# A change to a kernel

A Trainium2 kernel in raw Bass for eight cores. Each change is traced through the code before it is run; then its result is given, and at the end why.

## The inputs

From the reference program:

~~~python
D_MODEL = 2048
BATCH = 1
SEQ = 8192
DEPTH = 2
DEC_BATCH = 16
DEC_SEQ = 16
PAST_LEN = 1024
CHUNK = 64
N_MIXERS = 2
N_ATTN_LAYERS = (DEPTH + 1) // 2
N_CONV_LAYERS = DEPTH // 2
HEAD_DIM = 64
N_HEADS = D_MODEL // HEAD_DIM
N_KV_HEADS = 8
GROUP = N_HEADS // N_KV_HEADS
ATTN_WIDTH = N_HEADS * HEAD_DIM
KV_WIDTH = N_KV_HEADS * HEAD_DIM
WINDOW = 128
WIN_CHUNKS = WINDOW // CHUNK
ROT_DIM = HEAD_DIM // 4
ROPE_THETA = 500000.0
CONV_WIDTH = 31
CONV_CH = D_MODEL
LN_EPS = 1e-5
DEEPNORM_ALPHA = (2.0 * DEPTH) ** 0.25
DEEPNORM_BETA = (8.0 * DEPTH) ** -0.25
def setup_inputs(seed: int = 0) -> dict:
    key = jax.random.key(seed)
    ks = jax.random.split(key, 20)
    f32 = jnp.float32
    wc = min(WINDOW, PAST_LEN)
    nrm = lambda k, shape, s: jax.random.normal(k, shape, f32) * s
    return {
        'x_prompt': nrm(ks[0], (BATCH, SEQ, D_MODEL), 1.0),
        'x_sample': nrm(ks[1], (DEC_BATCH, DEC_SEQ, D_MODEL), 1.0),
        'cache_k': nrm(ks[2], (N_ATTN_LAYERS, DEC_BATCH, wc, N_KV_HEADS, HEAD_DIM), 1.0),
        'cache_v': nrm(ks[3], (N_ATTN_LAYERS, DEC_BATCH, wc, N_KV_HEADS, HEAD_DIM), 1.0),
        'state_conv': nrm(ks[4], (N_CONV_LAYERS, DEC_BATCH, CONV_WIDTH - 1, CONV_CH), 0.5),
        'attn_w_in': nrm(ks[5], (N_ATTN_LAYERS, D_MODEL, 2 * ATTN_WIDTH + 2 * KV_WIDTH), D_MODEL ** -0.5),
        'attn_sink': nrm(ks[6], (N_ATTN_LAYERS, N_HEADS), 0.5),
        'attn_w_out': nrm(ks[7], (N_ATTN_LAYERS, ATTN_WIDTH, D_MODEL), DEEPNORM_BETA * ATTN_WIDTH ** -0.5),
        'conv_w_in': nrm(ks[8], (N_CONV_LAYERS, D_MODEL, 3 * CONV_CH), D_MODEL ** -0.5),
        'conv_w_dw': nrm(ks[9], (N_CONV_LAYERS, CONV_WIDTH, CONV_CH), CONV_WIDTH ** -0.5),
        'conv_b_dw': nrm(ks[10], (N_CONV_LAYERS, CONV_CH), 0.02),
        'conv_ln_g': 1.0 + nrm(ks[11], (N_CONV_LAYERS, CONV_CH), 0.02),
        'conv_ln_b': nrm(ks[12], (N_CONV_LAYERS, CONV_CH), 0.02),
        'conv_w_out': nrm(ks[13], (N_CONV_LAYERS, CONV_CH, D_MODEL), DEEPNORM_BETA * CONV_CH ** -0.5),
        'post_ln_g': 1.0 + nrm(ks[14], (DEPTH, D_MODEL), 0.02),
        'post_ln_b': nrm(ks[15], (DEPTH, D_MODEL), 0.02),
    }
~~~

## The kernel

This version passes the check below. Parts that the changes do not touch are left out, as marked.

~~~python
import numpy as np
import concourse.bass as bass
import concourse.mybir as mybir
from concourse.bass_utils import run_bass_kernel_spmd
from contextlib import ExitStack
F32 = mybir.dt.float32
BF = mybir.dt.bfloat16
AF = mybir.ActivationFunctionType
OP = mybir.AluOpType
NCORES = 8
ALPHA = float((2.0 * 2) ** 0.25)
EPS = 1e-5
NEG = -30000.0
NSLOT = 1280
NU = 288
NC = 280
NE = 7
GATE_BLOCKS = ((128, 512), (640, 512), (1152, 128))
W_ORDER = (4, 5, 6, 0, 7, 1, 8, 2, 9, 3)
RANGES = ((0, 92), (92, 92), (184, 88))
TILES_C = [(i, i * 128 - 128, 128) for i in range(1, 10)]
TILES_E = [(0, 0), (0, 1), (1, 0), (1, 1), None, (2, 0), (2, 1), (3, 0), (3, 1)]
def conv_order(ct):
    if ct < 2:
        return [(p, r) for r in range(3) for p in "abg"]
    c = [("c", 4 * (ct - 2) + b) for b in range(4)]
    if ct == 15:
        d = [("c", 56 + b) for b in range(4)]
        return [("a", 0), ("b", 0), c[0], ("a", 1), ("b", 1), c[1], ("a", 2), c[2], ("b", 2), c[3],
                ("g", 0), d[0], ("g", 1), d[1], ("g", 2), d[2], d[3]]
    return [("a", 0), ("b", 0), c[0], ("g", 0), ("a", 1), c[1], ("b", 1), ("g", 1), c[2], ("a", 2), ("b", 2), c[3],
            ("g", 2)]
def attn_items():
    items = []
    for jj in range(4):
        for j in range(2, 19):
            if j % 2 == 0:
                i1, i2 = j // 2 - 1, j // 2
            else:
                i1, i2 = (j - 1) // 2, (j - 3) // 2
            items.append(("p", i1, i2, j, jj, 64, 64 * j - 128))
        for b in range(2):
            items.append(("s", b, 9, 19 + b, jj, 16, 1024 + 64 + 32 * b))
    return items
# ... lines 45 to 48 left out
    def flush(n):
        batch = pending[:n]
        ev.append(("flush", num["f"], num["e"], batch))
        num["f"] += 1
        for entry in batch:
            num["e"] += 1
            done[entry[:3]] = num["e"]
        del pending[:n]
    def tok(kind, j, i):
        ev.append(("tok", num["c"], num["t"], kind, j, i, num["r"]))
        num["c"] += 1
        num["t"] += 1
        if kind != "v":
            pending.append((kind, j, i, num["r"]))
            num["r"] += 1
            if len(pending) == 3:
                flush(2)
    def ready(k):
        kind, _, _, j, jj, _, _ = items[k]
        return k < len(items) and ("q", jj, j // 2 if kind == "p" else 9) in done
    def score():
        ev.append(("score", num["ns"]))
        num["ns"] += 1
    def attend(n, queries):
        for _ in range(n):
            k = num["nv"]
            if k == len(items) or not ready(k):
                return
            if num["ns"] == k:
                score()
            if num["ns"] == k + 1 < len(items) and ready(k + 1):
                score()
            ev.append(("value", k, queries and k % 2 == 1))
            num["nv"] += 1
# ... lines 83 to 113 left out
def build_nc():
    nc = bass.Bass("TRN2", target_bir_lowering=False)
    pe, act, dve, pool, sp = nc.tensor, nc.scalar, nc.vector, nc.gpsimd, nc.sync
    def din(name, shape):
        return nc.dram_tensor(name, list(shape), F32, kind="ExternalInput").ap()
    def dout(name, shape):
        return nc.dram_tensor(name, list(shape), F32, kind="ExternalOutput").ap()
# ... lines 121 to 139 left out
    plgd = din("plg", [2, 128, 2048])
    plbd = din("plb", [2, 128, 2048])
    identd = din("ident", [128, 128])
    y_p = dout("y_p", [1024, 2048])
    y_s = dout("y_s", [2, 16, 2048])
# ... lines 145 to 150 left out
    x1s = nc.dram_tensor("x1s", [1152, 2048], F32, kind="Internal").ap()
    us = [nc.dram_tensor("us%d" % i, [128, 4, 288], BF, kind="Internal").ap() for i in range(2)]
    cs = [nc.dram_tensor("cs%d" % i, [4, 128, 280], BF, kind="Internal").ap() for i in range(2)]
    top = {"at": 16512}
    def sb(name, shape, dt, at=None):
        size = int(np.prod(shape[1:])) * (4 if dt == F32 else 2)
        size = (size + 31) // 32 * 32
        if at is None:
            at = top["at"]
            top["at"] = at + size
        return nc.alloc_sbuf_tensor_at(name, list(shape), dt, offset=at), at + size
    B1, _ = sb("B1", [128, 16, NSLOT], BF)
    B2, _ = sb("B2", [128, 16, 1152], BF)
    Wc = [sb("W%d" % i, [128, 16, 512], BF)[0] for i in range(3)]
    identb, _ = sb("identb", [128, 128], BF)
    ident32, _ = sb("ident32", [128, 128], F32)
    onesb, _ = sb("onesb", [128, 64], BF)
    pmask, _ = sb("pmask", [128, 4, 128], F32)
    cmask, _ = sb("cmask", [128, 32], BF)
    cosT, _ = sb("cosT", [128, 10, 8], F32)
    sinT, _ = sb("sinT", [128, 10, 8], F32)
    kmA, _ = sb("kmAs", [128, 24], F32)
    kmB, _ = sb("kmBs", [128, 24], F32)
    hv, _ = sb("hvs", [128, 1], F32)
    esk, _ = sb("esk", [128, 16], F32)
    epst, _ = sb("epst", [128, 1], F32)
    bpoly, _ = sb("bpolys", [128, 64], F32)
    clg, _ = sb("clgs", [128, 16], F32)
    clb, _ = sb("clbs", [128, 16], F32)
    base = top["at"]
    oB1, oB2, oW = 16512, 16512 + 40960, 16512 + 40960 + 36864
    TOP = 229368 // 32 * 32
# ... lines 183 to 246 left out
    stT, _ = sb("stT", [128, 16, 64], BF, p)
    hs, p = sb("hs", [128, 16, 32], BF, p)
# ... lines 249 to 285 left out
    Wk = [Wk0[:, i, :] for i in range(5)] + [Wk6[:, i, :] for i in range(3)] + [Wk9[:, i, :] for i in range(8)]
# ... lines 287 to 289 left out
    lnGe, p = sb("lnGe", [128, 2048], F32, oW)
    mr4 = []
    for i in range(3):
        t, p = sb("mr4_%d" % i, [128, NC], F32, p)
        mr4.append(t)
    mr4.append(mr3)
    assert p <= oW + 12288
    lnBe, p = sb("lnBe", [128, 2048], F32, pe0)
    x32e = []
    for i in range(3):
        ut_at = p
        t, p = sb("x32e_%d" % i, [128, 2048], F32, p)
        x32e.append(t)
    ut_sb, _ = sb("ut_sb", [64, 2048], F32, ut_at)
    stte, p = sb("stte", [128, 4, 6], F32, p)
    mve, p = sb("mve", [128, 2], F32, p)
    sde, p = sb("sde", [128, 1], F32, p)
    rstde, p = sb("rstde", [128, 1], F32, p)
    assert p <= TOP - 12288
    def ps(es, name, shape, dt):
        return es.enter_context(nc.psum_tensor(name, list(shape), dt))
    with ExitStack() as es:
        psA = [ps(es, "psA%d" % i, [128, 512], F32) for i in range(2)]
        psQ = ps(es, "psQ", [128, 1024], BF)
        pS = [ps(es, "pS%d" % i, [128, 512], F32) for i in range(3)]
        pOD = [ps(es, "pOD%d" % i, [128, 512], F32) for i in range(2)]
    with ExitStack() as es:
# ... lines 317 to 334 left out
        pE = [ps(es, "pE%d" % i, [128, 512], F32) for i in range(4)]
        pR = [ps(es, "pR%d" % i, [128, 512], F32) for i in range(4)]
    def sem(name):
        return nc.alloc_semaphore(name=name)
    const_ld, lnc_ld, lne_ld, v_ld, st_ld, wp_ld = (
        sem(x) for x in ("const_ld", "lnc_ld", "lne_ld", "vc_ld", "st_ld", "wp_ld"))
# ... lines 341 to 346 left out
    xe_ld = [sem("xe_ld%d" % i) for i in range(3)]
# ... lines 348 to 350 left out
    y_st = [sem("y_st%d" % i) for i in range(3)]
# ... lines 352 to 364 left out
        sem(x) for x in ("den_dve", "rcp_dve", "ln_act", "rcp_act", "og_dve", "att_pool"))
    yc_pe, zc_dve, stc_dve, sdc_act, nc_dve = (sem(x) for x in ("yc_pe", "zc_dve", "stc_dve", "sdc_act", "normc_dve"))
    ye_pe, ze_dve, ste_dve, sde_act, ne_dve = (sem(x) for x in ("ye_pe", "ze_dve", "ste_dve", "sde_act", "norme_dve"))
    x1b_act, x1T_pe, x1T_act = sem("x1b_act"), sem("x1T_pe"), sem("x1T_act")
    stT_pe, stT_dve = sem("stT_pe"), sem("stT_dve")
    a_pe, b_pe, g_pe, sig_act, sg_act, u_dve, fix_pool = (
        sem(x) for x in ("a_pe", "b_pe", "g_pe", "sig_act", "sg_act", "u_dve", "fix_pool"))
    e_pool, conv_pe, c_act, s1_dve, s2_dve = (sem(x) for x in ("e_pool", "conv_pe", "c_act", "s1_dve", "s2_dve"))
    sum_pe, m2_act, var_dve, sdv_act, r_dve, mr_dve = (
        sem(x) for x in ("sum_pe", "m2_act", "var_dve", "sdv_act", "r_dve", "mr_dve"))
    zm_dve, zs_dve, sw_act, h_pool = (sem(x) for x in ("zm_dve", "zs_dve", "sw_act", "h_pool"))
    rp_act, sce_act, ne_pool = sem("rp_act"), sem("sce_act"), sem("norme_pool")
    ut_pe, ut_act = sem("ut_pe"), sem("ut_act")
    EV, EVAC = stage_a()
    ITEMS = attn_items()
    NI = len(ITEMS)
    FLUSH_OF = {p[3]: e[1] for e in EV if e[0] == "flush" for p in e[3] if p[0] != "c"}
    N_FLUSH = sum(e[0] == "flush" for e in EV)
    FREE, AFTER, g = {}, {}, 0
    for e in EV:
        if e[0] == "tok":
            FREE[e[1]] = (vtail_dve, e[5] - 7) if e[3] == "v" and e[5] >= 8 else (proj_act, e[2] + 1)
            g = e[1] + 1
        elif e[0] == "gate":
            FREE[e[1]] = (gt_dve, e[2] + 1)
            g = e[1] + 1
        elif e[0] == "end":
            AFTER[e[1]] = g
    def phases(ap, n):
        return ap[:, 0:4 * n].rearrange("p (s t) -> p s t", s=4)
    def xe_loaded(n):
        return 16 * (n // 3 + 1) + (16 if n % 3 == 1 and n >= 4 else 0)
    def sync_engine():
        for dst, src in ((ident32[:], identd), (cosT[:].rearrange("p a b -> p (a b)"), cosd),
                         (sinT[:].rearrange("p a b -> p (a b)"), sind), (kmA[:], kmAd), (kmB[:], kmBd),
                         (hv[:], hvd), (esk[:], sinkd), (bpoly[:], bpolyd), (clg[:], clgd), (clb[:], clbd)):
            sp.dma_start(out=dst, in_=src).then_inc(const_ld, 16)
        sp.wait_ge(rot_dve, 9)
        sp.dma_start(out=nk_p[0:64, :], in_=t32[0][64:128, :]).then_inc(kv_st, 16)
        sp.wait_ge(rot_dve, 10)
        sp.dma_start(out=nk_p[64:128, :], in_=t32[1][0:64, :]).then_inc(kv_st, 16)
        for b in range(2):
            sp.dma_start(out=nk_s[b, 112:128, :], in_=t32[1][64 + 32 * b:80 + 32 * b, :]).then_inc(kv_st, 16)
        sp.wait_ge(vtail_dve, 1)
        sp.dma_start(out=nv_p[0:64, :], in_=t32[0][64:128, :]).then_inc(kv_st, 16)
        sp.wait_ge(vtail_dve, 2)
        sp.dma_start(out=nv_p[64:128, :], in_=t32[1][0:64, :]).then_inc(kv_st, 16)
# ... lines 412 to 418 left out
        sp.wait_ge(kv_st, 128)
        sp.dma_start(out=lnGc[:], in_=plgd[0]).then_inc(lnc_ld, 16)
        sp.dma_start(out=lnBc[:], in_=plbd[0]).then_inc(lnc_ld, 16)
        def load_xc(n):
            i = TILES_C[n][0]
            sp.dma_start(out=x32c[n % 3][:], in_=xcat[i * 128:(i + 1) * 128, :]).then_inc(xc_ld[n % 3], 16)
        for n in range(3):
            load_xc(n)
        for n in range(9):
            sp.wait_ge(nc_dve, n + 1)
            sp.dma_start(out=x1s[n * 128:(n + 1) * 128, :], in_=x32c[n % 3][:]).then_inc(x1_st[n % 3], 16)
            if n + 3 < 9:
                sp.wait_ge(x1b_act, n + 1)
                sp.wait_ge(x1_st[n % 3], 16 * (n // 3 + 1))
                load_xc(n + 3)
        def results_back(ct):
            for b in range(4):
                sp.wait_ge(c_act, 4 * ct + b + 1)
                if ct >= 2 and b == 0:
                    sp.wait_ge(c_ld[ct % 2], 64 * (ct // 2))
                sp.dma_start(out=cs[ct % 2][b], in_=cst[b][:]).then_inc(c_st[b], 16)
            for b in range(4):
                sp.wait_ge(c_st[b], 16 * (ct + 1))
                sp.dma_start(out=Cn[32 * b:32 * b + 32, ct, :, :],
                             in_=cs[ct % 2][b].rearrange("(s c) t -> c s t", s=4)).then_inc(c_ld[ct % 2], 16)
# ... lines 444 to 451 left out
                             in_=Ust[ct % 2][32 * b:32 * b + 32, :, :]).then_inc(us_st[ct % 2], 16)
            sp.wait_ge(us_st[ct % 2], 64 * (ct // 2 + 1))
            if ct >= 3:
                sp.wait_ge(conv_pe, 4 * (ct - 2))
            sp.dma_start(out=Up[ct % 3][:], in_=us[ct % 2]).then_inc(up_ld[ct % 3], 16)
            if ct >= 1:
                results_back(ct - 1)
        results_back(15)
        sp.wait_ge(g_pe, 48)
        sp.dma_start(out=lnGe[:], in_=plgd[1]).then_inc(lne_ld, 16)
        def load_xe(n):
            if TILES_E[n] is None:
                sp.dma_start(out=x32e[n % 3][0:16, :], in_=x1s[1088:1104, :]).then_inc(xe_ld[n % 3], 16)
                sp.dma_start(out=x32e[n % 3][16:32, :], in_=x1s[1120:1136, :]).then_inc(xe_ld[n % 3], 16)
            else:
                s, half = TILES_E[n]
                r0 = 64 + s + 512 * half
                sp.dma_start(out=x32e[n % 3][:], in_=x1s[r0:r0 + 509:4, :]).then_inc(xe_ld[n % 3], 16)
        def store_y(n):
            if n < 8:
                sp.wait_ge(ne_pool, n + 1)
            else:
                sp.wait_ge(ne_dve, 1)
            if TILES_E[n] is None:
                sp.dma_start(out=y_s[0], in_=x32e[n % 3][0:16, :]).then_inc(y_st[n % 3], 16)
                sp.dma_start(out=y_s[1], in_=x32e[n % 3][16:32, :]).then_inc(y_st[n % 3], 16)
            else:
                s, half = TILES_E[n]
                r0 = s + 512 * half
                sp.dma_start(out=y_p[r0:r0 + 509:4, :], in_=x32e[n % 3][:]).then_inc(y_st[n % 3], 16)
        sp.wait_ge(conv_pe, 64)
        load_xe(0)
        sp.wait_ge(sum_pe, 4)
        load_xe(1)
        sp.dma_start(out=lnBe[:], in_=plbd[1]).then_inc(lne_ld, 16)
        sp.wait_ge(ut_act, 1)
        for s in range(4):
            t0 = 1 if s < 2 else 0
            r0 = 4 * t0 + s - 2
            sp.dma_start(out=nc_p[r0:30:4, :], in_=ut_sb[16 * s + t0:16 * s + 8, :]).then_inc(ut_st, 16)
            for b in range(2):
                sp.dma_start(out=nc_s[b, 14 + s:30:4, :], in_=ut_sb[16 * s + 8 + 4 * b:16 * s + 12 + 4 * b, :]
                             ).then_inc(ut_st, 16)
        sp.wait_ge(ut_st, 192)
        load_xe(2)
        for n in range(9):
            store_y(n)
            if n + 3 < 9:
                sp.wait_ge(y_st[n % 3], xe_loaded(n))
                load_xe(n + 3)
        sp.wait_ge(kv_st, 128)
        sp.wait_ge(cache_st, 96)
        sp.wait_ge(ut_st, 192)
        for i in range(3):
            sp.wait_ge(y_st[i], xe_loaded(6 + i))
    def pe_project(n, out, lhsT, rhs, done_sem):
        for kk in range(16):
            ins = pe.matmul(out, lhsT=lhsT(kk), rhs=rhs(kk), start=(kk == 0), stop=(kk == 15))
        ins.then_inc(done_sem, 1)
    def tensor_engine():
        pe.wait_ge(const_dve, 1)
        def group(c, blk, lhsT, rhs, cols=512):
            first = c in (0, AFTER[0], AFTER[1], AFTER[2], AFTER[3], AFTER[4], AFTER[5], AFTER[6], AFTER[7], AFTER[8])
            if first:
                pe.wait_ge(wa_ld[blk % 3], 16 * (blk // 3 + 1))
            if c >= 2:
                pe.wait_ge(*FREE[c - 2])
            for kk in range(16):
                if first and kk == 8:
                    pe.wait_ge(wb_ld[blk % 3], 16 * (blk // 3 + 1))
                ins = pe.matmul(psA[c % 2][:, 0:cols], lhsT=lhsT(kk), rhs=rhs(kk), start=(kk == 0), stop=(kk == 15))
            ins.then_inc(proj_pe, 1)
# ... lines 524 to 600 left out
        def x1_transposes(n):
            pe.wait_ge(x1b_act, n + 1)
            if n >= 1:
                pe.wait_ge(x1T_act, n)
            for kk in range(16):
                ins = pe.transpose(out=pT[:, kk * 128:(kk + 1) * 128], in_=x1b[:, kk * 128:(kk + 1) * 128],
                                   identity=identb[:])
            ins.then_inc(x1T_pe, 1)
        g = 0
        for n, (i, c0, m) in enumerate(TILES_C):
            for cg in range(4):
                if n == 0:
                    pe.wait_ge(wo_ld[cg], 16)
                if g >= 6:
                    pe.wait_ge(zc_dve, g - 5)
                W = Wo[cg]
# ... lines 617 to 624 left out
        def project(ct, part, r):
            it = 3 * ct + r
            p, made, free, col = pp[part]
            t0, n = RANGES[r]
            if it >= 2:
                pe.wait_ge(free, it - 1)
            for kk in range(16):
                ins = pe.matmul(phases(p[it % 2], n), lhsT=cw[ct % 2][:, kk, col * 128:(col + 1) * 128],
                                rhs=x1T[:, kk, :, t0:t0 + n], start=(kk == 0), stop=(kk == 15))
            ins.then_inc(made, 1)
        def depthwise(k):
            ct, b = k // 4, k % 4
            if b == 0:
                pe.wait_ge(up_ld[ct % 3], 16 * (ct // 3 + 1))
            pe.wait_ge(e_pool, k + 1)
            if k >= 2:
                pe.wait_ge(s1_dve, k - 1)
            for j in range(9):
                ins = pe.matmul(pc[k % 2][:, 0:NC], lhsT=E4[k % NE][:, 4 * (8 - j):4 * (8 - j) + 4, :],
                                rhs=Up[ct % 3][:, b, j:j + NC], start=(j == 0), stop=(j == 8))
            ins.then_inc(conv_pe, 1)
# ... lines 646 to 668 left out
        pe.wait_ge(s2_dve, 65)
        pe.wait_ge(sg_act, 48)
        for s in range(4):
            pe.matmul(pst[s][0][:, 0:NC], lhsT=pmask[:, s, :], rhs=S1[:], start=True, stop=True)
            pe.matmul(pst[s][1][:, 0:NC], lhsT=pmask[:, s, :], rhs=S2[:], start=True, stop=True).then_inc(sum_pe, 1)
        pe.wait_ge(mr_dve, 2)
        for ct in range(16):
            ins = pe.transpose(out=pU[:, ct * 128:(ct + 1) * 128], in_=utail[:, ct, :], identity=ident32[:])
        ins.then_inc(ut_pe, 1)
        pe.wait_ge(mr_dve, 4)
        for n, tile in enumerate(TILES_E):
            m = 32 if tile is None else 128
            for cg in range(4):
                if n >= 1:
                    pe.wait_ge(ze_dve, 4 * (n - 1) + cg + 1)
                for kk in range(16):
                    if n == 0 and cg == 0 and kk in (0, 5, 8, 11, 14):
                        pe.wait_ge(co_ld[(0, 5, 8, 11, 14).index(kk)], 16)
                    if cg == 0 and kk % 4 == 0:
                        pe.wait_ge(h_pool, 4 * n + (kk // 4 + 1 if tile is not None else 4))
                    if tile is None:
                        h = hs[:, kk, :]
                    else:
                        s, half = tile
                        h = G4[:, kk, s, 8 + 128 * half:136 + 128 * half]
                    ins = pe.matmul(pE[cg][0:m, :], lhsT=h, rhs=Wk[kk][:, cg * 512:(cg + 1) * 512],
                                    start=(kk == 0), stop=(kk == 15))
                ins.then_inc(ye_pe, 1)
    def scalar_engine():
        act.wait_ge(const_ld, 160)
        act.activation(out=esk[:], in_=esk[:], func=AF.Exp).then_inc(esk_act, 1)
        act.wait_ge(esk_act, 1)
        act.activation(out=esk[:], in_=esk[:], func=AF.Copy, scale=2.0).then_inc(esk_act, 1)
        divided = 0
        for ev in EV:
            if ev[0] == "x" and ev[1] % 2 == 0:
                p = ev[1]
                act.wait_ge(xT_pe, p + 1)
                act.activation(out=B1[:, :, p * 128:(p + 1) * 128], in_=psT[:].rearrange("p (k n) -> p k n", k=16),
                               func=AF.Copy).then_inc(xT_act, 1)
            elif ev[0] == "tok":
                _, c, t, kind, j, i, r = ev
                act.wait_ge(proj_pe, c + 1)
                if kind == "v":
                    act.activation(out=V[:, i, :], in_=psA[c % 2][:], func=AF.Copy).then_inc(proj_act, 1)
                else:
                    if r >= 2:
                        act.wait_ge(q16_pool, r - 1)
                    if kind == "q":
                        act.wait_ge(kv_st, 128)
                    act.activation(out=t32[r % 2][:], in_=psA[c % 2][:], func=AF.Copy).then_inc(proj_act, 1)
            elif ev[0] == "gate":
                _, c, m, j, g, c0, n = ev
                act.wait_ge(proj_pe, c + 1)
                if m >= 1:
                    act.wait_ge(gt_dve, m)
                act.activation(out=tg[:, 0:n], in_=psA[c % 2][:, 0:n], func=AF.Tanh, scale=0.5).then_inc(gt_act, 1)
            elif ev[0] == "score":
                k = ev[1]
                _, _, _, bcol, jj, nq, _ = ITEMS[k]
                n4 = 4 * nq
                for h in range(2):
# ... lines 731 to 736 left out
                    act.activation(out=P2[k % 2][:, h * n4:(h + 1) * n4], in_=pS[u % 3][:, 256:256 + n4], func=AF.Exp,
                                   bias=kmB[:, bcol:bcol + 1], scale=0.125).then_inc(P_act, 1)
            elif ev[0] == "value" and ev[2]:
                k = ev[1]
                n4 = 4 * ITEMS[k][5]
                act.wait_ge(den_dve, k + 1)
                act.wait_ge(og_dve, k)
                act.activation(out=rD[:, 0:n4], in_=Dsb[:, 0:n4], func=AF.Ln).then_inc(ln_act, 1)
                divided += 1
                act.wait_ge(ln_act, divided)
                act.activation(out=rD[:, 0:n4], in_=rD[:, 0:n4], func=AF.Exp, scale=-1.0).then_inc(rcp_act, 1)
        def x1_cast(n):
            act.wait_ge(nc_dve, n + 1)
            if n >= 1:
                act.wait_ge(x1T_pe, n)
            act.activation(out=x1b[:], in_=x32c[n % 3][:], func=AF.Copy).then_inc(x1b_act, 1)
        def x1_deviation(n):
            act.wait_ge(stc_dve, 4 * n + 2)
            act.activation(out=sdc[:], in_=mvc[:, 1:2], func=AF.Sqrt, bias=epst[:], scale=1.0).then_inc(sdc_act, 1)
        def x1_evac(n):
            pv = pT[:].rearrange("p (k t s) -> p k s t", k=16, s=4)
            act.wait_ge(x1T_pe, n + 1)
            if n == 0:
                act.activation(out=x1T[:, :, :, 0:24], in_=pv[:, :, :, 8:32], func=AF.Copy).then_inc(x1T_act, 1)
            elif n < 8:
                t0 = 24 + 32 * (n - 1)
                act.activation(out=x1T[:, :, :, t0:t0 + 32], in_=pv, func=AF.Copy).then_inc(x1T_act, 1)
            else:
                act.activation(out=x1T[:, :, :, 248:264], in_=pv[:, :, :, 0:16], func=AF.Copy)
                act.activation(out=x1T[:, :, :, 264:268], in_=pv[:, :, :, 16:20], func=AF.Copy)
                act.activation(out=x1T[:, :, :, 268:272], in_=pv[:, :, :, 24:28], func=AF.Copy).then_inc(x1T_act, 1)
        for n in range(8):
            x1_deviation(n)
# ... lines 770 to 772 left out
        def half_tanh(ct, r):
            it = 3 * ct + r
            n = 4 * RANGES[r][1]
            act.wait_ge(b_pe, it + 1)
            if it >= 2:
                act.wait_ge(u_dve, it - 1)
            act.activation(out=sig[it % 2][:, 0:n], in_=pb[it % 2][:, 0:n], func=AF.Tanh, scale=0.5).then_inc(sig_act, 1)
        def gate(ct, r):
            it = 3 * ct + r
            t0, n = RANGES[r]
            act.wait_ge(g_pe, it + 1)
            act.activation(out=G4[:, ct, :, t0:t0 + n], in_=phases(pg[it % 2], n), func=AF.Silu).then_inc(sg_act, 1)
        def depthwise_out(k):
            act.wait_ge(conv_pe, k + 1)
            if k >= 4:
                act.wait_ge(c_st[k % 4], 16 * (k // 4))
            act.activation(out=cst[k % 4][:], in_=pc[k % 2][:, 0:NC], func=AF.Identity, bias=bpoly[:, k:k + 1], scale=1.0)
            if k >= 2:
                act.wait_ge(s2_dve, k)
            act.activation(out=sq[k % 2][:], in_=pc[k % 2][:, 0:NC], func=AF.Square, bias=bpoly[:, k:k + 1],
                           scale=1.0).then_inc(c_act, 1)
        for ct in range(16):
            for part, r in conv_order(ct):
# ... lines 796 to 807 left out
        def squared_mean(s):
            act.wait_ge(sum_pe, s + 1)
            act.activation(out=m2[s][:], in_=pst[s][0][:, 0:NC], func=AF.Square, scale=1.0 / 2048).then_inc(m2_act, 1)
        def swish(n):
            for q in range(4):
                act.wait_ge(zs_dve, 4 * n + (4 if TILES_E[n] is None else q + 1))
                w = 64 if TILES_E[n] is None else 128
                for ct in range(4 * q, 4 * q + 4):
                    ins = act.activation(out=zt[n % 2][:, ct, 0:w], in_=zt[n % 2][:, ct, 0:w], func=AF.Silu,
                                         bias=clb[:, ct:ct + 1], scale=clg[:, ct:ct + 1])
                ins.then_inc(sw_act, 1)
        def deviation(s):
            act.wait_ge(var_dve, s + 1)
            act.activation(out=m2[s][:], in_=r4[s][:], func=AF.Sqrt, bias=epst[:], scale=1.0).then_inc(sdv_act, 1)
        def y_deviation(n):
            m = 32 if TILES_E[n] is None else 128
            act.wait_ge(ste_dve, 4 * n + 2)
            act.activation(out=sde[0:m, :], in_=mve[0:m, 1:2], func=AF.Sqrt, bias=epst[0:m, :],
                           scale=1.0).then_inc(sde_act, 1)
        squared_mean(0)
        for s in range(1, 4):
            squared_mean(s)
            deviation(s - 1)
        deviation(3)
        swish(0)
        act.wait_ge(ut_pe, 1)
        act.activation(out=ut_sb[:], in_=pU[:], func=AF.Copy, scale=0.5).then_inc(ut_act, 1)
        act.wait_ge(ut_act, 1)
        for s in range(4):
            act.wait_ge(mr_dve, s + 1)
            act.activation(out=pR[s][:, 0:256], in_=r4[s][:, 0:256], func=AF.Copy)
            act.activation(out=pR[s][:, 256:512], in_=mr4[s][:, 0:256], func=AF.Copy).then_inc(rp_act, 1)
        swish(1)
        for n in range(9):
            y_deviation(n)
            if n + 2 < 9:
                swish(n + 2)
            if n < 8:
                m = 32 if TILES_E[n] is None else 128
                act.wait_ge(ste_dve, 4 * n + 4)
                act.activation(out=x32e[n % 3][0:m, :], in_=x32e[n % 3][0:m, :], func=AF.Copy,
                               scale=rstde[0:m, 0:1]).then_inc(sce_act, 1)
    def vector_tail(n, m, banks, zb, lnG, lnB, stt, mv, sd, rstd, made, xld, xld_at, ln_ld, z_dve, st_dve,
                    sd_act, norm_dve, used):
        for cg in range(4):
            dve.wait_ge(made, 4 * n + cg + 1)
            if cg == 0:
                dve.wait_ge(xld, xld_at)
                if n >= 1:
                    dve.wait_ge(st_dve, 4 * n)
            cs = slice(cg * 512, (cg + 1) * 512)
            dve.scalar_tensor_tensor(out=zb[0:m, cs], in0=zb[0:m, cs], scalar=ALPHA, in1=banks[cg][0:m, :],
                                     op0=OP.mult, op1=OP.add).then_inc(z_dve, 1)
            dve.wait_ge(z_dve, 4 * n + cg + 1)
            ins = dve.bn_stats(out=stt[0:m, cg, :], in_=zb[0:m, cs])
        ins.then_inc(st_dve, 1)
        dve.wait_ge(st_dve, 4 * n + 1)
        dve.bn_aggr(out=mv[0:m, :], in_=stt[0:m, :, :].rearrange("p a b -> p (a b)")).then_inc(st_dve, 1)
        dve.wait_ge(st_dve, 4 * n + 2)
        if n == 0:
            dve.wait_ge(ln_ld, 32)
        dve.scalar_tensor_tensor(out=zb[0:m, :], in0=zb[0:m, :], scalar=mv[0:m, 0:1], in1=lnG[0:m, :],
                                 op0=OP.subtract, op1=OP.mult).then_inc(st_dve, 1)
        dve.wait_ge(sd_act, n + 1)
        if used is not None and n >= 1:
            dve.wait_ge(used, n)
        dve.reciprocal(out=rstd[0:m, :], in_=sd[0:m, :]).then_inc(st_dve, 1)
        if used is not None and n < 8:
            return
        dve.wait_ge(st_dve, 4 * n + 4)
        dve.scalar_tensor_tensor(out=zb[0:m, :], in0=zb[0:m, :], scalar=rstd[0:m, 0:1], in1=lnB[0:m, :],
                                 op0=OP.mult, op1=OP.add).then_inc(norm_dve, 1)
    def vector_engine():
        dve.wait_ge(const_ld, 160)
        dve.tensor_copy(out=identb[:], in_=ident32[:])
        for s in range(4):
            dve.memset(pmask[:, s, :], 0.0)
            dve.tensor_scalar(out=cmask[32 * s:32 * s + 32, :], in0=ident32[32 * s:32 * s + 32, 32 * s:32 * s + 32],
# ... lines 886 to 894 left out
        for ev in EV:
# ... lines 896 to 900 left out
            elif ev[0] == "tok":
# ... lines 902 to 917 left out
                dve.tensor_tensor(out=rv[2], in0=x2, in1=cb, op=OP.mult)
                dve.tensor_tensor(out=rv[3], in0=x1, in1=sn, op=OP.mult).then_inc(rot1_dve, 1)
                dve.wait_ge(rot1_dve, r + 1)
                dve.tensor_tensor(out=x1, in0=rv[0], in1=rv[1], op=OP.subtract)
                dve.tensor_tensor(out=x2, in0=rv[2], in1=rv[3], op=OP.add).then_inc(rot_dve, 1)
            elif ev[0] == "flush":
                _, f, e, batch = ev
# ... lines 925 to 934 left out
            elif ev[0] == "gate":
# ... lines 936 to 939 left out
                dve.scalar_tensor_tensor(out=SG[j % 2][:, g, c0 - 128:c0 - 128 + n], in0=tg[:, 0:n], scalar=1.0,
                                         in1=psA[c % 2][:, 0:n], op0=OP.add, op1=OP.mult).then_inc(gt_dve, 1)
            elif ev[0] == "value":
                k = ev[1]
# ... lines 944 to 949 left out
                dve.tensor_tensor(out=Dsb[:, 0:n4].rearrange("p (g q) -> p g q", g=4),
                                  in0=pOD[k % 2][:, 256:256 + n4].rearrange("p (g q) -> p g q", g=4), in1=esb,
                                  op=OP.add).then_inc(den_dve, 1)
                if ev[2]:
                    on_act += 1
                    dve.wait_ge(rcp_act, on_act)
                else:
                    on_dve += 1
                    dve.wait_ge(den_dve, k + 1)
                    if k >= 1:
                        dve.wait_ge(og_dve, k)
                    dve.reciprocal(out=rD[:, 0:n4], in_=Dsb[:, 0:n4]).then_inc(rcp_dve, 1)
                    dve.wait_ge(rcp_dve, on_dve)
                if k >= 2:
                    dve.wait_ge(att_pool, k - 1)
                dve.tensor_tensor(out=og[k % 2][:, 0:n4], in0=pOD[k % 2][:, 0:n4], in1=rD[:, 0:n4],
                                  op=OP.mult).then_inc(og_dve, 1)
        for n, (i, c0, m) in enumerate(TILES_C):
            vector_tail(n, m, [pC[(4 * n + cg) % 6] for cg in range(4)], x32c[n % 3], lnGc, lnBc, sttc, mvc, sdc,
                        rstdc, yc_pe, xc_ld[n % 3], 16 * (n // 3 + 1), lnc_ld, zc_dve, stc_dve, sdc_act, nc_dve, None)
        def gated(ct, r):
# ... lines 971 to 973 left out
            U = Ust[ct % 2]
# ... lines 975 to 988 left out
        def sums(k):
            dve.wait_ge(c_act, k + 1)
            if k >= 1:
                dve.wait_ge(s2_dve, k + 1)
            dve.scalar_tensor_tensor(out=S1[:], in0=pc[k % 2][:, 0:NC], scalar=bpoly[:, k:k + 1], in1=S1[:],
                                     op0=OP.add, op1=OP.add).then_inc(s1_dve, 1)
            dve.tensor_tensor(out=S2[:], in0=S2[:], in1=sq[k % 2][:], op=OP.add).then_inc(s2_dve, 1)
        for ct in range(16):
            for part, r in conv_order(ct):
                if part == "b":
                    if ct == 0 and r == 2:
                        dve.wait_ge(stT_pe, 1)
                        dve.tensor_scalar(out=stT[:].rearrange("p c n -> p (c n)"), in0=pT[:, 0:1024], scalar1=2.0,
                                          scalar2=None, op0=OP.mult).then_inc(stT_dve, 1)
                        dve.memset(S1[:], 0.0)
                        dve.memset(S2[:], 0.0).then_inc(s2_dve, 1)
# ... lines 1005 to 1011 left out
        def variance(s):
            dve.wait_ge(m2_act, s + 1)
            dve.scalar_tensor_tensor(out=r4[s][:], in0=pst[s][1][:, 0:NC], scalar=1.0 / 2048, in1=m2[s][:],
                                     op0=OP.mult, op1=OP.subtract).then_inc(var_dve, 1)
        def statistics(s):
            dve.wait_ge(sdv_act, s + 1)
            dve.reciprocal(out=r4[s][:], in_=m2[s][:]).then_inc(r_dve, 1)
            dve.wait_ge(r_dve, s + 1)
            dve.scalar_tensor_tensor(out=mr4[s][:], in0=pst[s][0][:, 0:NC], scalar=1.0 / 2048, in1=r4[s][:],
                                     op0=OP.mult, op1=OP.mult).then_inc(mr_dve, 1)
        def scaled(n):
            z = zt[n % 2]
            if n >= 2:
                dve.wait_ge(h_pool, 4 * (n - 1))
            if TILES_E[n] is None:
                for s in range(4):
                    dve.tensor_tensor(out=z[:, :, 16 * s:16 * s + 16], in0=Cn[:, :, s, 264:280],
                                      in1=r4[s][:, 264:280].unsqueeze(1).broadcast_to([128, 16, 16]),
                                      op=OP.mult).then_inc(zm_dve, 1)
                dve.wait_ge(zm_dve, 4 * (n + 1))
                for s in range(4):
                    dve.tensor_tensor(out=z[:, :, 16 * s:16 * s + 16], in0=z[:, :, 16 * s:16 * s + 16],
                                      in1=mr4[s][:, 264:280].unsqueeze(1).broadcast_to([128, 16, 16]),
                                      op=OP.subtract).then_inc(zs_dve, 1)
                return
            s, half = TILES_E[n]
            fs = slice(128 * half, 128 * half + 128)
            for q in range(4):
                cs = slice(4 * q, 4 * q + 4)
                if n == 0:
                    dve.wait_ge(c_ld[0], 64 * (2 * q + 2))
                    dve.wait_ge(c_ld[1], 64 * (2 * q + 2))
                if n == 0:
                    r, mr = r4[s][:, fs], mr4[s][:, fs]
                else:
                    r, mr = pR[s][:, fs], pR[s][:, 256 + 128 * half:384 + 128 * half]
                    dve.wait_ge(rp_act, s + 1)
                dve.tensor_tensor(out=z[:, cs, :], in0=Cn[:, cs, s, fs], in1=r.unsqueeze(1).broadcast_to([128, 4, 128]),
                                  op=OP.mult).then_inc(zm_dve, 1)
                dve.wait_ge(zm_dve, 4 * n + q + 1)
                dve.tensor_tensor(out=z[:, cs, :], in0=z[:, cs, :], in1=mr.unsqueeze(1).broadcast_to([128, 4, 128]),
                                  op=OP.subtract).then_inc(zs_dve, 1)
        dve.wait_ge(s2_dve, 65)
        variance(0)
        variance(1)
        statistics(0)
        dve.wait_ge(mr_dve, 1)
        scaled(0)
        variance(2)
        variance(3)
        for s in range(1, 4):
            statistics(s)
        dve.wait_ge(mr_dve, 4)
        scaled(1)
        for n, tile in enumerate(TILES_E):
            if n + 2 < 9:
                scaled(n + 2)
            vector_tail(n, 32 if tile is None else 128, pE, x32e[n % 3], lnGe, lnBe, stte,
                        mve, sde, rstde, ye_pe, xe_ld[n % 3], xe_loaded(n), lne_ld, ze_dve, ste_dve, sde_act, ne_dve, sce_act)
    def load_wa(wb, half):
        c0 = W_ORDER[wb] * 512
        pool.dma_start(out=Wc[wb % 3][:, 8 * half:8 * half + 8, :],
                       in_=wina[1024 * half:1024 * half + 1024, c0:c0 + 512].rearrange("(k p) n -> p k n", p=128)
                       ).then_inc((wa_ld, wb_ld)[half][wb % 3], 16)
    def load_cw(ct):
        pool.dma_start(out=cw[ct % 2][:], in_=cwin[:, ct * 384:(ct + 1) * 384].rearrange("(k p) n -> p k n", p=128)
                       ).then_inc(cw_ld[ct % 2], 16)
    def load_cout(k, dst, k0, k1):
        pool.dma_start(out=dst, in_=cwout[k0 * 128:k1 * 128, :].rearrange("(k p) n -> p k n", p=128)
                       ).then_inc(co_ld[k], 16)
    def gpsimd_engine():
        def load_xb(p):
            pool.dma_start(out=xb16[p % 3][:], in_=xcat[p * 128:(p + 1) * 128, :]).then_inc(xb_ld[p % 3], 16)
        def load_wo(cg):
            pool.dma_start(out=Wo[cg][:], in_=waout[:, cg * 512:(cg + 1) * 512].rearrange("(k p) n -> p k n", p=128)
                           ).then_inc(wo_ld[cg], 16)
        load_xb(0)
        load_wa(0, 0)
# ... lines 1090 to 1092 left out
        for ev in EV:
# ... lines 1094 to 1109 left out
            elif ev[0] == "value":
# ... lines 1111 to 1114 left out
                pool.tensor_tensor(out=B2[:, jj * 4:(jj + 1) * 4, qc0:qc0 + nq],
                                   in0=og[k % 2][:, 0:4 * nq].rearrange("p (g q) -> p g q", g=4),
                                   in1=SG[jj % 2][:, :, qc0:qc0 + nq], op=OP.mult).then_inc(att_pool, 1)
            elif ev[0] == "end":
                b = ev[1]
# ... lines 1120 to 1138 left out
        def bands(ct):
            for k in range(4 * ct, 4 * ct + 4):
                if k >= NE:
                    pool.wait_ge(conv_pe, k - NE + 1)
                pool.tensor_tensor(out=E4[k % NE][:], in0=cmask[:].unsqueeze(1).broadcast_to([128, 36, 32]),
                                   in1=wpoly[:, k, :].unsqueeze(2).broadcast_to([128, 36, 32]),
                                   op=OP.mult).then_inc(e_pool, 1)
        pool.wait_ge(const_dve, 2)
        pool.wait_ge(wp_ld, 16)
# ... lines 1148 to 1151 left out
        for ct in range(16):
            U = Ust[ct % 2]
# ... lines 1154 to 1159 left out
            pool.tensor_scalar(out=U[:, :, 0:8], in0=U[:, :, 0:8], scalar1=hv[:, 0:1], scalar2=1.0, op0=OP.mult,
                               op1=OP.mult).then_inc(fix_pool, 1)
            if ct < 15:
                pool.wait_ge(g_pe, 3 * ct + 3)
# ... lines 1164 to 1178 left out
        def gate_out(n):
            z = zt[n % 2]
            for q in range(4):
                if TILES_E[n] is None:
                    pool.wait_ge(sw_act, 4 * n + 4)
                    h = G4[:, :, q, 264:272].rearrange("p c (b t) -> p c b t", b=2)
                    out = hs[:].rearrange("p c (b t s) -> p c b t s", b=2, s=4)[:, :, :, :, q]
                    zq = z[:, :, 16 * q:16 * q + 16].rearrange("p c (b t) -> p c b t", t=4)[:, :, 0:4:3, :]
                else:
                    s, half = TILES_E[n]
                    pool.wait_ge(sw_act, 4 * n + q + 1)
                    out = h = G4[:, 4 * q:4 * q + 4, s, 8 + 128 * half:136 + 128 * half]
                    zq = z[:, 4 * q:4 * q + 4, :]
                pool.tensor_tensor(out=out, in0=zq, in1=h, op=OP.mult).then_inc(h_pool, 1)
        gate_out(0)
        gate_out(1)
        for n in range(8):
            if n + 2 < 9:
                gate_out(n + 2)
            m = 32 if TILES_E[n] is None else 128
            pool.wait_ge(sce_act, n + 1)
            pool.tensor_tensor(out=x32e[n % 3][0:m, :], in0=x32e[n % 3][0:m, :], in1=lnBe[0:m, :],
                               op=OP.add).then_inc(ne_pool, 1)
    sync_engine()
    tensor_engine()
    scalar_engine()
    vector_engine()
    gpsimd_engine()
    return nc
def _perm_q():
    perm = np.zeros(2048, dtype=np.int64)
    for j in range(4):
        for g in range(4):
            for half in range(2):
                for d in range(64):
                    perm[(j * 4 + g) * 128 + half * 64 + d] = ((2 * j + half) * 4 + g) * 64 + d
    return perm
_NC_CACHE = {}
def kernel(x_prompt, x_sample, cache_k, cache_v, state_conv, attn_w_in, attn_sink, attn_w_out,
# ... lines 1218 to 1246 left out
    bpoly = np.ascontiguousarray(np.tile(np.asarray(conv_b_dw, f)[0].reshape(64, 32).T, (4, 1)))
# ... lines 1248 to 1307 left out
    R = res.results
# ... lines 1309 to 1319 left out
~~~

## The check

Each version is built for the chip and then run in the instruction-level simulator with its race detector on. The run must end, and the outputs must be finite and agree with the reference within bounds. A version can fail by a data race, a semaphore race, a deadlock, NaN or inf, wrong values, a read of memory that it has not written, or a refusal by the build. The simulator fills memory that was never written with NaN and refuses most reads of bytes that still belong to an earlier tile. The race detector takes semaphore waits and drains, with what follows from them, as order. Queue order serves between TensorE's matmuls and transposes, except in the row-tile case below; on another engine it does not order a compute instruction's write after an earlier compute instruction's read, whatever the distance. It also counts as data races, when nothing orders them, two engines on one PSUM bank and 32-partition quadrant, reads included; two matmuls from different row tiles of one tiling mode into one bank and quadrant; and two Pool instructions in which different Q7 cores both read or both write the same 16 partitions, the cores being counted from each operand's start partition. A wait on an engine's compute instruction covers its earlier compute instructions. Most reads of SBUF or PSUM bytes last written under another tensor's name are refused, padding included.

## Change 1, to the kernel above

~~~diff
--- before.py
+++ after.py
@@ -165,6 +165,7 @@
     identb, _ = sb("identb", [128, 128], BF)
     ident32, _ = sb("ident32", [128, 128], F32)
     onesb, _ = sb("onesb", [128, 64], BF)
+    oPM = top["at"]
     pmask, _ = sb("pmask", [128, 4, 128], F32)
     cmask, _ = sb("cmask", [128, 32], BF)
     cosT, _ = sb("cosT", [128, 10, 8], F32)
@@ -301,6 +302,13 @@
         t, p = sb("x32e_%d" % i, [128, 2048], F32, p)
         x32e.append(t)
     ut_sb, _ = sb("ut_sb", [64, 2048], F32, ut_at)
+    lnGs, _ = sb("lnGs", [128, 512], F32, oB1 + 32768)
+    lnBs, _ = sb("lnBs", [128, 512], F32, oPM)
+    gmask, ps_ = sb("gmask", [128, 128], F32, oB2 + 35840)
+    mvs, ps_ = sb("mvs", [128, 2], F32, ps_)
+    sds, ps_ = sb("sds", [128, 1], F32, ps_)
+    rstds, ps_ = sb("rstds", [128, 1], F32, ps_)
+    assert ps_ <= oW
     stte, p = sb("stte", [128, 4, 6], F32, p)
     mve, p = sb("mve", [128, 2], F32, p)
     sde, p = sb("sde", [128, 1], F32, p)
@@ -375,6 +383,7 @@
     zm_dve, zs_dve, sw_act, h_pool = (sem(x) for x in ("zm_dve", "zs_dve", "sw_act", "h_pool"))
     rp_act, sce_act, ne_pool = sem("rp_act"), sem("sce_act"), sem("norme_pool")
     ut_pe, ut_act = sem("ut_pe"), sem("ut_act")
+    lns_ld, gm_dve, smp_dve, smp_pe = sem("lns_ld"), sem("gm_dve"), sem("smp_dve"), sem("smp_pe")
     EV, EVAC = stage_a()
     ITEMS = attn_items()
     NI = len(ITEMS)
@@ -393,7 +402,7 @@
     def phases(ap, n):
         return ap[:, 0:4 * n].rearrange("p (s t) -> p s t", s=4)
     def xe_loaded(n):
-        return 16 * (n // 3 + 1) + (16 if n % 3 == 1 and n >= 4 else 0)
+        return 16 * (n // 3 + 1) + (112 if n % 3 == 1 and n >= 4 else 0)
     def sync_engine():
         for dst, src in ((ident32[:], identd), (cosT[:].rearrange("p a b -> p (a b)"), cosd),
                          (sinT[:].rearrange("p a b -> p (a b)"), sind), (kmA[:], kmAd), (kmB[:], kmBd),
@@ -461,8 +470,11 @@
         sp.dma_start(out=lnGe[:], in_=plgd[1]).then_inc(lne_ld, 16)
         def load_xe(n):
             if TILES_E[n] is None:
-                sp.dma_start(out=x32e[n % 3][0:16, :], in_=x1s[1088:1104, :]).then_inc(xe_ld[n % 3], 16)
-                sp.dma_start(out=x32e[n % 3][16:32, :], in_=x1s[1120:1136, :]).then_inc(xe_ld[n % 3], 16)
+                for cg in range(4):
+                    for b in range(2):
+                        sp.dma_start(out=x32e[n % 3][32 * cg + 16 * b:32 * cg + 16 * b + 16, 0:512],
+                                     in_=x1s[1088 + 32 * b:1104 + 32 * b, 512 * cg:512 * cg + 512]
+                                     ).then_inc(xe_ld[n % 3], 16)
             else:
                 s, half = TILES_E[n]
                 r0 = 64 + s + 512 * half
@@ -473,8 +485,11 @@
             else:
                 sp.wait_ge(ne_dve, 1)
             if TILES_E[n] is None:
-                sp.dma_start(out=y_s[0], in_=x32e[n % 3][0:16, :]).then_inc(y_st[n % 3], 16)
-                sp.dma_start(out=y_s[1], in_=x32e[n % 3][16:32, :]).then_inc(y_st[n % 3], 16)
+                for cg in range(4):
+                    for b in range(2):
+                        sp.dma_start(out=y_s[b, :, 512 * cg:512 * cg + 512],
+                                     in_=x32e[n % 3][32 * cg + 16 * b:32 * cg + 16 * b + 16, 0:512]
+                                     ).then_inc(y_st[n % 3], 16)
             else:
                 s, half = TILES_E[n]
                 r0 = s + 512 * half
@@ -483,6 +498,10 @@
         load_xe(0)
         sp.wait_ge(sum_pe, 4)
         load_xe(1)
+        for cg in range(4):
+            for dst, src in ((lnGs, plgd), (lnBs, plbd)):
+                sp.dma_start(out=dst[32 * cg:32 * cg + 32, :], in_=src[1, 0:32, 512 * cg:512 * cg + 512]
+                             ).then_inc(lns_ld, 16)
         sp.dma_start(out=lnBe[:], in_=plbd[1]).then_inc(lne_ld, 16)
         sp.wait_ge(ut_act, 1)
         for s in range(4):
@@ -678,6 +697,15 @@
         pe.wait_ge(mr_dve, 4)
         for n, tile in enumerate(TILES_E):
             m = 32 if tile is None else 128
+            if tile is None:
+                pe.wait_ge(h_pool, 4 * n + 4)
+                pe.wait_ge(ze_dve, 4 * n - 3)
+                for kk in range(16):
+                    for cg in range(4):
+                        ins = pe.matmul(pE[0][32 * cg:32 * cg + 32, :], lhsT=hs[:, kk, :],
+                                        rhs=Wk[kk][:, cg * 512:(cg + 1) * 512], start=(kk == 0), stop=(kk == 15))
+                ins.then_inc(ye_pe, 4)
+                continue
             for cg in range(4):
                 if n >= 1:
                     pe.wait_ge(ze_dve, 4 * (n - 1) + cg + 1)
@@ -694,6 +722,10 @@
                     ins = pe.matmul(pE[cg][0:m, :], lhsT=h, rhs=Wk[kk][:, cg * 512:(cg + 1) * 512],
                                     start=(kk == 0), stop=(kk == 15))
                 ins.then_inc(ye_pe, 1)
+                if n == 5 and cg == 1:
+                    pe.wait_ge(gm_dve, 1)
+                    pe.wait_ge(smp_dve, 2)
+                    pe.matmul(pR[0][:, 0:2], lhsT=gmask[:], rhs=mve[:], start=True, stop=True).then_inc(smp_pe, 1)
     def scalar_engine():
         act.wait_ge(const_ld, 160)
         act.activation(out=esk[:], in_=esk[:], func=AF.Exp).then_inc(esk_act, 1)
@@ -820,10 +852,12 @@
             act.wait_ge(var_dve, s + 1)
             act.activation(out=m2[s][:], in_=r4[s][:], func=AF.Sqrt, bias=epst[:], scale=1.0).then_inc(sdv_act, 1)
         def y_deviation(n):
-            m = 32 if TILES_E[n] is None else 128
-            act.wait_ge(ste_dve, 4 * n + 2)
-            act.activation(out=sde[0:m, :], in_=mve[0:m, 1:2], func=AF.Sqrt, bias=epst[0:m, :],
-                           scale=1.0).then_inc(sde_act, 1)
+            if TILES_E[n] is None:
+                act.wait_ge(smp_dve, 4)
+                act.activation(out=sds[:], in_=mvs[:, 1:2], func=AF.Sqrt, bias=epst[:], scale=-1.0).then_inc(sde_act, 1)
+            else:
+                act.wait_ge(ste_dve, 4 * n + 2)
+                act.activation(out=sde[:], in_=mve[:, 1:2], func=AF.Sqrt, bias=epst[:], scale=1.0).then_inc(sde_act, 1)
         squared_mean(0)
         for s in range(1, 4):
             squared_mean(s)
@@ -838,15 +872,28 @@
             act.activation(out=pR[s][:, 0:256], in_=r4[s][:, 0:256], func=AF.Copy)
             act.activation(out=pR[s][:, 256:512], in_=mr4[s][:, 0:256], func=AF.Copy).then_inc(rp_act, 1)
         swish(1)
+        def finish(n):
+            if TILES_E[n] is None:
+                act.wait_ge(smp_dve, 6)
+                act.activation(out=x32e[n % 3][:, 0:512], in_=x32e[n % 3][:, 0:512], func=AF.Copy,
+                               scale=rstds[:, 0:1]).then_inc(sce_act, 1)
+            else:
+                act.wait_ge(ste_dve, 4 * n + 4)
+                act.activation(out=x32e[n % 3][:], in_=x32e[n % 3][:], func=AF.Copy,
+                               scale=rstde[:, 0:1]).then_inc(sce_act, 1)
         for n in range(9):
+            if n == 4:
+                swish(6)
+                continue
+            if n == 5:
+                y_deviation(4)
             y_deviation(n)
             if n + 2 < 9:
                 swish(n + 2)
+            if n == 5:
+                finish(4)
             if n < 8:
-                m = 32 if TILES_E[n] is None else 128
-                act.wait_ge(ste_dve, 4 * n + 4)
-                act.activation(out=x32e[n % 3][0:m, :], in_=x32e[n % 3][0:m, :], func=AF.Copy,
-                               scale=rstde[0:m, 0:1]).then_inc(sce_act, 1)
+                finish(n)
     def vector_tail(n, m, banks, zb, lnG, lnB, stt, mv, sd, rstd, made, xld, xld_at, ln_ld, z_dve, st_dve,
                     sd_act, norm_dve, used):
         for cg in range(4):
@@ -1063,11 +1110,50 @@
             statistics(s)
         dve.wait_ge(mr_dve, 4)
         scaled(1)
+        def sample_sums(n):
+            x = x32e[n % 3]
+            dve.wait_ge(ye_pe, 4 * n + 4)
+            dve.wait_ge(xe_ld[n % 3], xe_loaded(n))
+            dve.wait_ge(ste_dve, 4 * n)
+            dve.wait_ge(sde_act, n)
+            dve.scalar_tensor_tensor(out=x[:, 0:512], in0=x[:, 0:512], scalar=ALPHA, in1=pE[0][:], op0=OP.mult,
+                                     op1=OP.add).then_inc(ze_dve, 4)
+            dve.wait_ge(ze_dve, 4 * n + 4)
+            dve.bn_stats(out=stte[:, 0, :], in_=x[:, 0:512]).then_inc(ste_dve, 4)
+            dve.wait_ge(ste_dve, 4 * n + 4)
+            dve.bn_aggr(out=mve[:], in_=stte[:, 0, :]).then_inc(smp_dve, 1)
+            dve.wait_ge(smp_dve, 1)
+            dve.scalar_tensor_tensor(out=mve[:, 1:2], in0=mve[:, 0:1], scalar=mve[:, 0:1], in1=mve[:, 1:2],
+                                     op0=OP.mult, op1=OP.add).then_inc(smp_dve, 1)
+        def sample_norm(n):
+            x = x32e[n % 3]
+            dve.wait_ge(smp_pe, 1)
+            dve.tensor_copy(out=mvs[:], in_=pR[0][:, 0:2]).then_inc(smp_dve, 1)
+            dve.wait_ge(smp_dve, 3)
+            dve.scalar_tensor_tensor(out=mvs[:, 1:2], in0=mvs[:, 0:1], scalar=mvs[:, 0:1], in1=mvs[:, 1:2],
+                                     op0=OP.mult, op1=OP.subtract).then_inc(smp_dve, 1)
+            dve.wait_ge(lns_ld, 128)
+            dve.scalar_tensor_tensor(out=x[:, 0:512], in0=x[:, 0:512], scalar=mvs[:, 0:1], in1=lnGs[:],
+                                     op0=OP.subtract, op1=OP.mult).then_inc(smp_dve, 1)
+        for s in range(4):
+            ins = dve.tensor_scalar(out=gmask[32 * s:32 * s + 32, :].rearrange("p (a b) -> p a b", a=4),
+                                    in0=ident32[32 * s:32 * s + 32, 32 * s:32 * s + 32].unsqueeze(1).broadcast_to([32, 4, 32]),
+                                    scalar1=0.25, scalar2=None, op0=OP.mult)
+        ins.then_inc(gm_dve, 1)
         for n, tile in enumerate(TILES_E):
+            if tile is None:
+                sample_sums(n)
+                scaled(n + 2)
+                continue
             if n + 2 < 9:
                 scaled(n + 2)
-            vector_tail(n, 32 if tile is None else 128, pE, x32e[n % 3], lnGe, lnBe, stte,
+            if n == 5:
+                sample_norm(4)
+            vector_tail(n, 128, pE, x32e[n % 3], lnGe, lnBe, stte,
                         mve, sde, rstde, ye_pe, xe_ld[n % 3], xe_loaded(n), lne_ld, ze_dve, ste_dve, sde_act, ne_dve, sce_act)
+            if n == 5:
+                dve.wait_ge(sde_act, 5)
+                dve.reciprocal(out=rstds[:], in_=sds[:]).then_inc(smp_dve, 1)
     def load_wa(wb, half):
         c0 = W_ORDER[wb] * 512
         pool.dma_start(out=Wc[wb % 3][:, 8 * half:8 * half + 8, :],
@@ -1195,10 +1281,15 @@
         for n in range(8):
             if n + 2 < 9:
                 gate_out(n + 2)
-            m = 32 if TILES_E[n] is None else 128
+            if n == 4:
+                continue
+            if n == 5:
+                pool.wait_ge(sce_act, 5)
+                pool.wait_ge(lns_ld, 128)
+                pool.tensor_tensor(out=x32e[1][:, 0:512], in0=x32e[1][:, 0:512], in1=lnBs[:],
+                                   op=OP.add).then_inc(ne_pool, 1)
             pool.wait_ge(sce_act, n + 1)
-            pool.tensor_tensor(out=x32e[n % 3][0:m, :], in0=x32e[n % 3][0:m, :], in1=lnBe[0:m, :],
-                               op=OP.add).then_inc(ne_pool, 1)
+            pool.tensor_tensor(out=x32e[n % 3][:], in0=x32e[n % 3][:], in1=lnBe[:], op=OP.add).then_inc(ne_pool, 1)
     sync_engine()
     tensor_engine()
     scalar_engine()
~~~

### Trace

1. The hunks, in order.
   - `oPM` records the address of `pmask`.
   - New buffers: `lnGs` at `oB1 + 32768`, `lnBs` at `oPM`, and `gmask`, `mvs`, `sds`, `rstds` from `oB2 + 35840`.
   - New semaphores: `lns_ld`, `gm_dve`, `smp_dve`, `smp_pe`.
   - `xe_loaded` changes its extra from 16 to 112.
   - `load_xe` and `store_y` use eight DMAs for tile 4, on `x32e[1]`, in four 32-partition groups.
   - SP adds eight `lns_ld` loads.
   - PE gives tile 4 its own column-tiled branch into `pE[0]`, and adds a `gmask` matmul into `pR[0]` at `n == 5 and cg == 1`.
   - ACT changes `y_deviation`, adds `finish`, and moves tile 4's tail into trip 5.
   - DVE adds `sample_sums`, `sample_norm`, the `gmask` writes, and a reciprocal into `rstds` after trip 5's `vector_tail`.
   - Pool moves tile 4's add into trip 5.

2. Space and names. `lnBs` is 512 × 4 = 2048 bytes, and `pmask` is 4 × 128 × 4 = 2048 bytes, so the overlay is exact. The last reads of `pmask` are the `pst` matmuls; SP passes `sp.wait_ge(sum_pe, 4)` before the `lns_ld` loads. The `gmask` group takes 512 + 32 + 32 + 32 = 608 bytes of the 1024 left below `oW`, so the assert holds. Which older tensors lie at `oB1 + 32768` and `oB2 + 35840` is in left-out lines and is not guessed at. All six names are written before their first reads: `gmask` by the four `tensor_scalar` calls, `lnGs` and `lnBs` by DMA, `mvs` by `tensor_copy`, `sds` by ACT, `rstds` by DVE.

3. DMA counts. `x32e[1]` serves n = 1, 4, 7. Loads add 16, then 8 × 16 = 128, then 16, reaching 16, 144, 160. `xe_loaded(1)` = 16; `xe_loaded(4)` = 32 + 112 = 144; `xe_loaded(7)` = 48 + 112 = 160. The stores give the same totals on `y_st[1]`. `lns_ld` gets 8 × 16 = 128, matching `wait_ge(lns_ld, 128)`.

4. PE, tile 4. Does writing `pE[0]` early clash with DVE's reads? `pe.wait_ge(ze_dve, 4 * n - 3)` is ze_dve ≥ 13, which is tile 3's read of bank 0. Only `pE[0]` is written here. Output starts are 0, 32, 64, 96, each 32 columns wide. The Trainium skill's PSUM page makes the zero region bank × quadrant, so the four interleaved groups do not clear one another's bits; they share one row tile with K = 128. `ye_pe` goes from 16 to 20. Tile 5 then waits ze_dve 17 to 20, all supplied by `then_inc(ze_dve, 4)`, and makes ye_pe 21 to 24. No conflict remains in those banks.

5. PE, `pR[0]`. Earlier users are ACT's copies and DVE's `scaled(1)`, the only tile with s = 0 that reads `pR`. The matmul waits smp_dve ≥ 2, an increment DVE issues long after `scaled(1)`, with DVE waits on that chain (zm_dve, zs_dve) between. DVE's read waits smp_pe 1. The matmul reads `mve`; the next write of `mve` is tile 5's `bn_aggr`, after `sample_norm` has waited smp_pe 1. This one is ordered.

6. `smp_dve`, counted in DVE order.
   - `sample_sums(4)`: `bn_aggr` makes 1, the square-and-add makes 2.
   - `sample_norm(4)`: `tensor_copy` 3, variance 4, subtract-and-scale 5.
   - The reciprocal `dve.reciprocal(out=rstds[:], in_=sds[:]).then_inc(smp_dve, 1)` makes 6.
   
   The sixth is placed after the call `vector_tail(n, 128, pE, ...)` of trip n = 5. Nothing else increments `smp_dve`.

7. `ste_dve` and `sde_act`. Tiles 0 to 3 give ste_dve 16; `sample_sums` adds 4, making 20, so tile 5's `dve.wait_ge(st_dve, 4 * n)` is met. ACT skips trip 4 except for `swish(6)`, then in trip 5 issues `y_deviation(4)` (waits smp_dve 4, makes sde_act 5) and `y_deviation(5)` (waits ste_dve 22, makes sde_act 6). Tile 5's `bn_aggr` makes ste_dve 22, so ACT passes both.

8. `sce_act`, by hand. Trips 0 to 3: `finish(0..3)` make 4. Trip 4: `swish(6)` and `continue`, no increment. Trip 5: `y_deviation(4)`, `y_deviation(5)`, `swish(7)`, then `finish(4)`, which makes 5, then `finish(5)`, which makes 6. `finish(4)` begins with `act.wait_ge(smp_dve, 6)`.

9. Does anything before DVE's sixth `smp_dve` need sce_act 5? Inside `vector_tail`, with `used` = `sce_act`:
   `if used is not None and n >= 1: dve.wait_ge(used, n)`.
   For n = 5 this is sce_act ≥ 5, and it stands before the reciprocal into `rstde`. In the old code that fifth increment came from tile 4's scaling in ACT's trip 4. Now it comes only from `finish(4)`.
   - DVE in `vector_tail(5)` waits sce_act 5.
   - sce_act 5 is made by ACT's `finish(4)`, which waits smp_dve 6.
   - smp_dve 6 is made by DVE's reciprocal into `rstds`, which follows `vector_tail(5)` on the same queue.
   
   The queue is in order, so DVE cannot reach the reciprocal while it stands at the wait. This is a cycle of two engines. Could ACT give sce_act 5 some other way? `finish(5)` follows `finish(4)` on ACT, and its own wait, ste_dve 24, needs the blocked reciprocal as well. The cycle has no exit.

10. Is that point reached, or does something stall earlier? Trip 4 on DVE: `sample_sums(4)` needs ye_pe 20, hence h_pool 20, from `gate_out(4)`, issued in Pool's trip 2. `scaled(6)` needs h_pool 20 likewise. Trip 5: `scaled(7)` needs h_pool 24, from `gate_out(5)` in Pool's trip 3, after `swish(5)` in ACT's trip 3. `sample_norm(4)` needs smp_pe 1, from PE's tile 5 after cg 1, whose h_pool waits reach 24. `x32e[2]` for tile 5 is loaded after `store_y(2)`. sde_act 6 is available by step 7. So execution arrives at the wait of step 9 and stops there.

11. Remaining places. Pool's trip 5 waits sce_act 5 and hangs with them; SP's `store_y(4)` waits ne_pool 5 and never gets it. The arithmetic is otherwise sound: `gmask` holds 0.25 at equal residues mod 32, so the matmul averages the mean and mean-square over four column groups; the variance is kept negated and `scale=-1.0` restores it. Operands look legal: `sample_norm` takes one PSUM input per instruction, and the `gmask` inputs and outputs share each quadrant.

12. Weighing. The circular wait of step 9 is certain on every schedule and rests wholly on printed lines. The hidden overlays of step 2 are a possible race but nothing printed shows one. The forecast is a hang: DVE at `wait_ge(sce_act, 5)` in tile 5, ACT at `wait_ge(smp_dve, 6)` in `finish(4)`.

Verdict before the run: it deadlocks (chance of passing: 2 in 100).

### Result

The version deadlocked.

~~~text
DeadlockException: Deadlock detected!
simulate(): machine quiescent with 5 timeline(s) still parked — deadlock:
  Core 0: ACT waits for DVE, DVE waits for ACT.
  Core 0: ACT is stuck at I-10798 (EventSemaphore, just before kernel.py:878): smp_dve (Sem222) is 5 and must be >= 6. DVE I-12999 (Reciprocal, kernel.py:1156) would add 1, but comes 3 instructions after I-12996, where DVE is stuck.
  Core 0: DVE is stuck at I-12996 (EventSemaphore, just before kernel.py:921): sce_act (Sem216) is 4 and must be >= 5. ACT I-10799 (Activation, kernel.py:878) would add 1, but comes 1 instruction after I-10798, where ACT is stuck; 3 more instructions would add to it.
  Core 0: PL is stuck at I-13831 (EventSemaphore, just before kernel.py:1289): sce_act (Sem216) is 4 and must be >= 5. ACT I-10799 (Activation, kernel.py:878) would add 1, but comes 1 instruction after I-10798, where ACT is stuck; 3 more instructions would add to it.
  Core 0: SP is stuck at I-702 (EventSemaphore, just before kernel.py:490): norme_pool (Sem217) is 4 and must be >= 5. PL I-13833 (TensorTensor, kernel.py:1289) would add 1, but comes 2 instructions after I-13831, where PL is stuck; 3 more instructions would add to it.
  Core 0: PE is stuck at I-8759 (EventSemaphore, just before kernel.py:722): ze_dve (Sem184) is 24 and must be >= 25. DVE I-13020 (TensorScalarPtr, kernel.py:906) would add 1, but comes 24 instructions after I-12996, where DVE is stuck; 11 more instructions would add to it.
~~~

## Trying a fix

Step 9 found this: DVE I-12996 is `dve.wait_ge(used, n)` at n = 5, `sce_act` 4 of 5; ACT I-10798 opens `finish(4)`, `smp_dve` 5 of 6. The wait guards `rstde`, which `finish(4)` no longer reads; its last reader, `finish(3)`, makes `sce_act` 4, so 4 suffices.

~~~diff
--- before.py
+++ after.py
@@ -918,5 +918,5 @@
         dve.wait_ge(sd_act, n + 1)
         if used is not None and n >= 1:
-            dve.wait_ge(used, n)
+            dve.wait_ge(used, 4 if n == 5 else n)
         dve.reciprocal(out=rstd[0:m, :], in_=sd[0:m, :]).then_inc(st_dve, 1)
         if used is not None and n < 8:
~~~

Tile 5's reciprocal still follows the last read of `rstde`, then DVE makes `smp_dve` 6, ACT makes `sce_act` 5 and 6, and Pool and SP follow. Tile 6 waits for 6, from `finish(5)`. Later totals agree: `sce_act` 8, `sde_act` 9, `y_st[1]` 160. The risk is what the hang hid: the overlays of `lnGs` and `gmask`, and the values of the sample tile. Chance of passing: 85 in 100.

The patched version passed the check.

The pass bears out the forecast: with 4 asked for in tile 5, both engines go on and the totals that follow are met. The patched version was not run on a chip. This is a cure: the wait still covers `finish(3)`, the last read of `rstde` before tile 5 rewrites it. It adds no order and gives up no part of the change. The printed code shows no second place to mend.

## Why change 1 failed

Each engine's stream stops at its wait, so a count that is made behind a wait cannot satisfy anything that this wait depends on. That rule comes from the code and the message.

In the earlier passing kernel ACT scaled tile 4 in its own trip, needing only tile 4's reciprocal, which stands in front of tile 5's wait. A chip would hang too (not run): the waits can never be met.

The trace in hindsight. The verdict before the run was right, by the right cause. Step 9 decided it, with steps 6 and 8.

Step 5 is right that `scaled(1)` is the only tile with s = 0 that reads `pR`: tile 0 reads `r4` and `mr4`, and tile 1, `(0, 1)`, is the only other tile with s = 0. It is false in one detail, in naming `zs_dve` among DVE's waits: in the printed code DVE waits there on `zm_dve`, and it is ACT's `swish` that waits on `zs_dve`. Its conclusion stands, since a wait on an engine's compute instruction covers its earlier compute instructions, so PE's wait for `smp_dve` 2 covers the reads of `scaled(1)`.

Step 2 left what older tensors lie under the overlays to left-out lines; the patched version, which keeps the overlays, passed, so the checker found no race there. The trace named no second definite fault, and the run showed none.

To carry over. When a tile's tail is moved later on two engines, recheck every shared wait indexed by tile number, such as `dve.wait_ge(used, n)`: find which instruction now makes that count, and whether it waits on something queued behind the wait.
